# A change to a kernel

A Trainium2 kernel in Tile. Each change is traced through the code before it is run; then its result is given, and at the end why.

## The inputs

From the reference program:

~~~python
D_MODEL = 1024
BATCH = 1
SEQ = 2048
DEPTH = 2
N_MEM = 256
N_MIXERS = 2
N_A = (DEPTH + 1) // 2
N_B = DEPTH // 2
MIX_WIDTH = D_MODEL
MEM_HEADS = 4
MEM_HEAD_DIM = MIX_WIDTH // 4 // MEM_HEADS
MEM_WIDTH = MEM_HEADS * MEM_HEAD_DIM
MIXER_WIDTH = MIX_WIDTH - MEM_WIDTH
GLA_HEADS = 4
GLA_DV = MIXER_WIDTH // GLA_HEADS
GLA_DK = GLA_DV // 2
GLA_HK = GLA_HEADS * GLA_DK
GLA_GATE_RANK = 16
GLA_GATE_TAU = 16.0
GLA_CHUNK = 64
GLA_IN = 2 * GLA_HK + MIXER_WIDTH + GLA_GATE_RANK + MEM_WIDTH + MIX_WIDTH
DIL_GROUPS = ((128, 1), (512, 4), (2048, 16))
DIL_HEADS = 6
DIL_HEAD_DIM = MIXER_WIDTH // DIL_HEADS
DIL_IN = len(DIL_GROUPS) * 3 * MIXER_WIDTH + MEM_WIDTH + MIX_WIDTH
ROPE_THETA = 500000.0
ROPE_DIM = DIL_HEAD_DIM // 4
NORM_EPS = 1e-6
kernel_name = "hybrid_gla_dilated_memxattn"
_drawn_inputs = setup_inputs
def setup_inputs(seed: int = 0) -> dict:
    key = jax.random.key(seed)
    ks = jax.random.split(key, 16)
    f32 = jnp.float32
    nrm = lambda k, shape, scale: jax.random.normal(k, shape, f32) * scale
    return {
        "x": nrm(ks[0], (BATCH, SEQ, D_MODEL), 1.0),
        "mem": nrm(ks[1], (BATCH, N_MEM, D_MODEL), 1.0),
        "mem_norm_w": 1.0 + nrm(ks[2], (D_MODEL,), 0.02),
        "norm_w": 1.0 + nrm(ks[3], (DEPTH, D_MODEL), 0.02),
        "w_memkv": nrm(ks[4], (DEPTH, D_MODEL, 2 * MEM_WIDTH), D_MODEL ** -0.5),
        "w_out": nrm(ks[5], (DEPTH, MIX_WIDTH, D_MODEL), MIX_WIDTH ** -0.5),
        "w_in_a": nrm(ks[6], (N_A, D_MODEL, GLA_IN), D_MODEL ** -0.5),
        "w_gate_up": nrm(ks[7], (N_A, GLA_GATE_RANK, GLA_HK), GLA_GATE_RANK ** -0.5),
        "b_gate": nrm(ks[8], (N_A, GLA_HK), 0.1),
        "gla_norm_w": 1.0 + nrm(ks[9], (N_A, GLA_DV), 0.02),
        "w_in_b": nrm(ks[10], (N_B, D_MODEL, DIL_IN), D_MODEL ** -0.5),
        "final_norm_w": 1.0 + nrm(ks[11], (D_MODEL,), 0.02),
    }
def setup_inputs(seed=0):
    import zlib
    import numpy as np
    out = dict(_drawn_inputs(seed))
    spreads = {}
    factors = {'mem_norm_w': 8.0,
     'norm_w': 3.057,
     'b_gate': 2.872,
     'gla_norm_w': 5.984,
     'final_norm_w': 2.829}
    for name, (base, spread) in spreads.items():
        noise = np.random.default_rng([zlib.crc32(name.encode()), seed]).standard_normal(out[name].shape)
        drawn = base * np.exp(spread * noise) if base else spread * noise
        out[name] = __import__('jax').numpy.asarray(drawn.astype(out[name].dtype))
    for name, factor in factors.items():
        out[name] = (out[name] * factor).astype(out[name].dtype)
    return out
~~~

## The kernel

This version passes the check below. Parts that the changes do not touch are left out, as marked.

~~~python
import math
from contextlib import ExitStack
import concourse.bass as bass
import concourse.tile as tile
from concourse import mybir
F32 = mybir.dt.float32
F32R = mybir.dt.float32r
F16 = mybir.dt.float16
BF16 = mybir.dt.bfloat16
I32 = mybir.dt.int32
AF = mybir.ActivationFunctionType
ALU = mybir.AluOpType
AX = mybir.AxisListType
P = 128
T = 2048
D = 1024
KT = 8
NB = 16
EPS = 1e-6
HA = 4
DK = 96
# ... lines 22 to 28 left out
MANUAL = ("PE", "DVE", "Activation", "Pool")
SUMS_AT = (6, 8, 10, 12, 13, 14)
SWAP = [(i + 16) % 32 for i in range(32)]
def trunk(ctx, tc, a, out):
    nc = tc.nc
    PE, V, A, G, SY = nc.tensor, nc.vector, nc.scalar, nc.gpsimd, nc.sync
    uid = [0]
    def tl(pool, shape, dt, tag):
        uid[0] += 1
        return pool.tile(shape, dt, name=f"{tag}_{uid[0]}", tag=tag)
    def pool(name, bufs=1, side="left", space=None):
        kw = {"space": space} if space is not None else {"side": side}
        return tc.tile_pool(name=name, bufs=bufs, **kw)
    PS = bass.MemoryType.PSUM
    ps_mm = ctx.enter_context(pool("ps_mm", 2, space=PS))
    ps_tr = ctx.enter_context(pool("ps_tr", 2, space=PS))
    ps_g = ctx.enter_context(pool("ps_g", 2, space=PS))
    ps_o = ctx.enter_context(pool("ps_o", 1, space=PS))
    ps_x = ctx.enter_context(pool("ps_x", 1, space=PS))
    dram = ctx.enter_context(pool("dram", 1, space=bass.MemoryType.DRAM))
    cp = ctx.enter_context(pool("const", 1))
    sp = ctx.enter_context(pool("small", 4))
    stg = ctx.enter_context(pool("stg", 1))
    def bank(p_):
        return tl(p_, [P, 512], F32, p_.name)
# ... lines 54 to 58 left out
    ident = cload("ident", [P, P])
    id16 = tl(cp, [P, P], F16, "id16")
    V.tensor_copy(id16, ident)
    ones = tl(cp, [P, P], BF16, "ones")
# ... lines 63 to 65 left out
    def col(n=1):
        ncol[0] += n
        return cols[:, ncol[0] - n:ncol[0]]
    eps = col()
    G.memset(eps, EPS)
    tiny = col()
    G.memset(tiny, 2.0 ** -40)
    lscale = col()
# ... lines 74 to 76 left out
    def bcast_row(ap, n):
        return bass.AP(tensor=ap.tensor, offset=ap.offset, ap=[[0, P], [1, n]])
    def pow2(dst_s, dst_inv, src, lo, target):
        e = tl(sp, [P, 1], F32, "p2e")
        V.tensor_scalar(out=e, in0=src, scalar1=lo, scalar2=None, op0=ALU.max)
        V.tensor_scalar(out=e.bitcast(I32), in0=e.bitcast(I32), scalar1=0x7F800000,
                        scalar2=None, op0=ALU.bitwise_and)
        V.tensor_scalar(out=dst_inv, in0=e, scalar1=1.0 / target, scalar2=None, op0=ALU.mult)
        V.reciprocal(dst_s, dst_inv)
# ... lines 86 to 89 left out
    def norm_scale(raw, junk, cps, dve_sq=False):
        rm = tl(sp, [P, 2], F32, "rm")
# ... lines 92 to 98 left out
        rb = tl(sp, [P, 1], BF16, "rb")
        V.tensor_tensor(out=rb, in0=rm[:, 0:1], in1=rm[:, 1:2], op=ALU.add)
        tot = bank(cps)[:, 0:1]
        PE.matmul(tot, ones, rb, start=True, stop=True)
        s = tl(sp, [P, 1], F32, "ws")
        A.activation(out=s, in_=tot, func=AF.Ln, bias=tiny)
        A.activation(out=s, in_=s, func=AF.Exp, scale=-0.5, bias=lscale)
        V.tensor_scalar(out=s.bitcast(I32), in0=s.bitcast(I32), scalar1=0x7F800000, scalar2=None,
                        op0=ALU.bitwise_and)
        inv = col()
        V.reciprocal(inv, s)
        return s, inv
    def load_w(wt, srcs, n, invh, staging, tag, cps, dve_sq=False):
        raw = tl(staging, [P, KT, n], F32, tag)
        for c0, ap in srcs:
            m = ap.shape[1]
            v = ap.rearrange("(k p) n -> p k n", p=P)
            for k0 in (0, 4):
                SY.dma_start(raw[:, k0:k0 + 4, c0:c0 + m], v[:, k0:k0 + 4, :])
        s, inv = norm_scale(raw, [wt[:, 1, 4 * i:4 * i + 4, :].bitcast(BF16) for i in range(2)], cps, dve_sq)
        for i in range(2):
            ks = slice(4 * i, 4 * i + 4)
            A.activation(out=wt[:, 0, ks], in_=raw[:, ks], func=AF.Copy, scale=s)
            V.scalar_tensor_tensor(out=wt[:, 1, ks], in0=raw[:, ks], scalar=s, in1=wt[:, 0, ks],
                                   op0=ALU.mult, op1=ALU.subtract)
        if invh is not None:
            V.tensor_tensor(out=inv, in0=inv, in1=invh, op=ALU.mult)
        return inv
    def load_w256(ap, invh, wpool, spool=None, cps=None):
        wt = tl(wpool, [P, 2, KT, 256], F16, "w")
# ... lines 129 to 131 left out
        A.activation(out=t, in_=ss, func=AF.Ln, scale=1.0 / dim, bias=eps)
        A.activation(out=t, in_=t, func=AF.Exp, scale=-0.5)
# ... lines 134 to 137 left out
        A.activation(out=j, in_=x, func=AF.Square, accum_out=ss)
        return ss
    def split_T(src, n, emit):
        for k0 in range(0, n, 4):
            k1 = min(k0 + 4, n)
            t = bank(ps_tr)
            for k in range(k0, k1):
                PE.transpose(t[:, (k - k0) * P:(k - k0 + 1) * P], src[:, k * P:(k + 1) * P], ident)
            emit(k0, k1, t[:, :(k1 - k0) * P])
    def split_P(src, n, hl, pt):
        fl = hl.rearrange("p a n -> p (a n)")
        hi, lo = fl[:, :n], fl[:, n:2 * n]
        A.activation(out=hi, in_=src, func=AF.Copy)
# ... lines 151 to 155 left out
        PE.matmul(o, sh, mh, start=first, stop=False)
        PE.matmul(o, sh, ml, start=False, stop=False)
        PE.matmul(o, sl, mh, start=False, stop=last)
# ... lines 159 to 162 left out
    def mem_kv(i, memT, spools):
# ... lines 164 to 169 left out
        for j, w in ((0, wk), (1, wv)):
# ... lines 171 to 176 left out
            rm = tl(sp, [P, 1], BF16, "rb")
            V.tensor_reduce(out=rm, in_=t, axis=AX.X, op=ALU.max, apply_absolute_value=True)
            tot = colsum(rm)
# ... lines 180 to 199 left out
        V.tensor_scalar(out=sc, in0=iq, scalar1=invs[0], scalar2=0.125 / SQ, op0=ALU.mult, op1=ALU.mult)
# ... lines 201 to 206 left out
        A.activation(out=q2[:, :, 0, :], in_=tv, func=AF.Copy, scale=SQ)
        V.scalar_tensor_tensor(out=q2[:, :, 1, :], in0=tv, scalar=SQ, in1=q2[:, :, 0, :], op0=ALU.mult,
                               op1=ALU.subtract)
# ... lines 210 to 240 left out
    def mem_pv(mem, sd, om, po):
# ... lines 242 to 245 left out
        for hh in range(2):
            pth, ptl = ps[hh]
            for jj in range(2):
                j = hh * 2 + jj
                for m in range(2):
                    ts = slice((jj * 2 + m) * P, (jj * 2 + m + 1) * P)
# ... lines 252 to 256 left out
        V.reciprocal(den, den)
        V.tensor_scalar(out=den, in0=den, scalar1=ov, scalar2=None, op0=ALU.mult)
        A.activation(out=om, in_=o[:, 256:512], func=AF.Copy)
        V.tensor_tensor(out=om, in0=o[:, 0:256], in1=om, op=ALU.add)
        omv = om.rearrange("p (h d) -> p h d", h=4)
        V.tensor_tensor(out=omv, in0=omv, in1=den.unsqueeze(2).to_broadcast([P, 4, 64]), op=ALU.mult)
    def silu(ps, n, inv, neg, dst, wk, etag="e"):
        e = tl(wk, [P, 512], F32, etag)
        for c0 in range(0, n, 512 if len(inv) == 1 else 256):
            j = c0 // 256
            w = min(n, 512) if len(inv) == 1 else 256
            V.tensor_scalar(out=e[:, c0:c0 + w], in0=ps[:, c0:c0 + w], scalar1=neg[j], scalar2=87.0,
                            op0=ALU.mult, op1=ALU.min)
        A.activation(out=e[:, :n], in_=e[:, :n], func=AF.Exp)
        A.activation(out=e[:, :n], in_=e[:, :n], func=AF.Ln, bias=one1)
        A.activation(out=e[:, :n], in_=e[:, :n], func=AF.Exp, scale=-1.0)
        for c0 in range(0, n, 512 if len(inv) == 1 else 256):
            j = c0 // 256
            w = min(n, 512) if len(inv) == 1 else 256
            V.scalar_tensor_tensor(out=dst[:, c0:c0 + w], in0=ps[:, c0:c0 + w], scalar=inv[j],
                                   in1=e[:, c0:c0 + w], op0=ALU.mult, op1=ALU.mult)
    def neg_of(inv):
        t = col()
        V.tensor_scalar(out=t, in0=inv, scalar1=-1.0, scalar2=None, op0=ALU.mult)
        return t
    x, w_in_a, w_in_b = a["x"], a["w_in_a"], a["w_in_b"]
    hT_d = [tl(dram, [P, 2, KT, P], F16, f"hTd{b}") for b in range(NB)]
    og_d = [tl(dram, [P, 768], F32, f"ogd{b}") for b in range(NB)]
    x1_d = tl(dram, [T, D], F32, "x1d")
    o_d = [[tl(dram, [P, T], F32, f"od{h}_{g}") for g in range(3)] for h in range(6)]
    st_d = [tl(dram, [2, 3, T], F32, f"std{h}") for h in range(6)]
    f_d = [tl(dram, [4, 3, 512], F32, f"fd{h}") for h in range(6)]
    kv_d = tl(dram, [2, 4, P, 512], F16, "kvd")
    a21_d = tl(dram, [P, 2, 4, T // 2], F16, "a21d")
    s_d = {n: tl(dram, [P, 8, 2, 4, P], F16, n + "d") for n in ("S1", "S2", "S3", "S4")}
    v_d = {(hp, g, i): tl(dram, [P, 4, 2, 4, P], F16, f"vd{hp}_{g}_{i}") for hp in range(3) for g in range(3)
           for i in range(2)}
    sg_d = {h: tl(dram, [P, T], F32, f"sgd{h}") for h in range(8)}
    qm_d = [tl(dram, [P, 4, 512], F16, f"qmd{c}") for c in range(4)]
    br_d = [tl(dram, [P, 4, KT, P], F32, f"brd{c}") for c in range(4)]
    pa_ctx = ctx.enter_context(ExitStack())
    wp = pa_ctx.enter_context(pool("wpa", 5))
    ca = pa_ctx.enter_context(pool("ca", 1))
    sga = pa_ctx.enter_context(pool("sga", 1))
    cn = pa_ctx.enter_context(pool("cn", 1))
    def norm_w_scaled(i, p_, apply=True):
        nwb = tl(p_, [P, D], F32, f"nwb{i}")
        SY.dma_start(nwb, bcast_row(a["norm_w"][i], D))
        m = tl(sp, [P, 1], F32, "rm")
        V.tensor_reduce(out=m, in_=nwb, axis=AX.X, op=ALU.max, apply_absolute_value=True)
        s = tl(sp, [P, 1], F32, "ws")
        inv = col()
        pow2(s, inv, m, 2.0 ** -20, 2.0 ** 9)
        if not apply:
            s0 = col()
            V.tensor_copy(s0, s)
            return nwb, inv, s0
        V.tensor_scalar(out=nwb, in0=nwb, scalar1=s, scalar2=None, op0=ALU.mult)
        return nwb, inv
    with ExitStack() as c1:
        k1 = c1.enter_context(pool("k1", 2, "right"))
        k2 = c1.enter_context(pool("k2", 1, "right"))
        k0 = c1.enter_context(pool("k0", 1, "right"))
        w1 = c1.enter_context(pool("w1", 1, "right"))
        s1 = c1.enter_context(pool("s1", 1, "right"))
        def load_x(b):
# ... lines 323 to 351 stand in the diff
                xts[b + 1] = load_x(b + 1)
            hl = tl(k2, [P, 2, D], F16, "hl")
            ss = tl(sp, [P, 1], F32, "ss")
            A.activation(out=hl[:, 1].bitcast(BF16), in_=xt, func=AF.Square, accum_out=ss)
            yield
            r = rstd_of(ss, 1, D)
            V.scalar_tensor_tensor(out=xt, in0=xt, scalar=r, in1=nw0, op0=ALU.mult, op1=ALU.mult)
            yield
            A.activation(out=hl[:, 0], in_=xt, func=AF.Copy, scale=sh0)
            yield
            V.scalar_tensor_tensor(out=hl[:, 1], in0=xt, scalar=sh0, in1=hl[:, 0], op0=ALU.mult, op1=ALU.subtract)
            hT = tl(k1, [P, 2, KT, P], F16, "hT")
# ... lines 364 to 381 stand in the diff
            SY.dma_start(wraw[r0:r0 + 16, :], a["w_gate_up"])
            if r0 != 32:
                SY.dma_start(wraw[r0 + 16:r0 + 17, :], a["b_gate"])
# ... lines 385 to 395 stand in the diff
            G.memset(t.bitcast(F32), 0.0)
            G.memset(t[:, 16:17].bitcast(F32), 1.0)
            G.memset(t[:, 80:81].bitcast(F32), 1.0)
            gls.append(t)
        tr2 = tl(k0, [P, 2, P], F32, "tr2")
# ... lines 401 to 407 stand in the diff
        cmask = tl(k2, [P, P], I32, "cmask")
        SY.dma_start(cmask, a["cmask"])
        ATs = []
        for i in range(2):
            t = tl(k2, [P, 512], F32, f"AT{i}")
            G.memset(t, 0.0)
# ... lines 414 to 429 stand in the diff
            glT = d["glT"] = tl(k2, [96, P], F32R, "glT")
            V.tensor_copy(glT, t[:96, :P])
        def pre_v(d, j):
            if j == 0:
                d["p1"] = bank(ps_mm)
            o = d["p1"][:, j * 256:(j + 1) * 256]
            proj(o, d["hT"], (wv0, wv1)[j], 0, 256)
# ... lines 437 to 443 stand in the diff
            la = d["la"] = tl(k2, [P, 384], F32, "la")
            A.activation(out=la, in_=z[:, :384], func=AF.Abs)
            A.activation(out=la, in_=la, func=AF.Exp, scale=-1.0)
            A.activation(out=la, in_=la, func=AF.Ln, bias=one1)
            V.scalar_tensor_tensor(out=la, in0=z[:, :384], scalar=0.0, in1=la, op0=ALU.min,
                                   op1=ALU.subtract)
        def pre_la(d):
            d["lah"] = tl(k2, [P, 384], F32R, "lah")
            d["lal"] = tl(k2, [P, 384], F32R, "lal")
            A.activation(out=d["lah"], in_=d["la"], func=AF.Copy)
            V.tensor_tensor(out=d["lal"], in0=d["la"], in1=d["lah"].bitcast(F32), op=ALU.subtract)
        def pre_eb(d):
            bb = bank(ps_g)
            PE.matmul(bb[:, :384], tri, d["lah"], start=True, stop=False)
            PE.matmul(bb[:, :384], tri, d["lal"], start=False, stop=True)
            for nm, sg_ in (("enb", -1.0), ("eb", 1.0)):
                d[nm] = tl(k1, [P, 384], F32, nm)
                A.activation(out=d[nm], in_=bb[:, :384], func=AF.Exp, scale=sg_)
        def pre_elb(d):
            br = bank(ps_g)
            PE.matmul(br[:, :384], rev, d["lah"], start=True, stop=False)
            PE.matmul(br[:, :384], rev, d["lal"], start=False, stop=True)
            for h in range(HA):
                PE.matmul(br[:DK, 384 + 2 * h:386 + 2 * h], d["la"][:, h * DK:(h + 1) * DK], ind, start=True,
                          stop=True)
            d["elb"] = tl(k1, [P, 384], F32, "elb")
            d["dec"] = tl(k1, [DK, 8], F32, "dec")
            A.activation(out=d["elb"], in_=br[:, :384], func=AF.Exp)
            A.activation(out=d["dec"], in_=br[:DK, 384:392], func=AF.Exp)
        def scaled(dst, ps, inv):
            V.scalar_tensor_tensor(out=dst, in0=ps, scalar=inv, in1=dst, op0=ALU.mult, op1=ALU.mult)
        def pre_k(d):
# ... lines 476 to 490 stand in the diff
            scaled(d["eb"][:, 0:256], d["p3"][:, 0:256], iqs[:, 0:1])
        def heads(t):
            return t.rearrange("p (h n) -> p h n", h=HA)
        def gla_T(d):
            d0 = d["dec"].rearrange("p (h c) -> p h c", c=2)[:, :, 0:1].to_broadcast([DK, HA, P])
            t = bank(ps_tr)
            for h in range(HA):
                PE.transpose(t[:DK, h * P:(h + 1) * P], d["enb"][:, h * DK:(h + 1) * DK], ident)
            kT = d["kT"] = tl(k1, [DK, 512], F32, "kT")
            A.activation(out=kT, in_=t[:DK, :], func=AF.Copy)
            t = bank(ps_tr)
            for h in range(HA):
                PE.transpose(t[:DK, h * P:(h + 1) * P], d["eb"][:, h * DK:(h + 1) * DK], ident)
            qT = d["qT"] = tl(k1, [DK, 512], F32, "qT")
            A.activation(out=qT, in_=t[:DK, :], func=AF.Copy)
            qs = d["qs"] = tl(k1, [DK, 512], F32, "qs")
            V.tensor_tensor(out=heads(qs), in0=heads(t[:DK, :]), in1=d0, op=ALU.mult)
        def gla_A(d):
            am = bank(ps_g)
            for h in range(HA):
                hs_ = slice(h * P, (h + 1) * P)
                PE.matmul(am[:, hs_], d["kT"][:, hs_], d["qT"][:, hs_], start=True, stop=True)
            AT = d["AT"] = ATs[d["b"] % 2]
            V.copy_predicated(heads(AT), cmask.unsqueeze(1).to_broadcast([P, HA, P]), heads(am))
        def gla_o(d, S):
            v, elb, dec, AT, qs = (d[k] for k in ("v", "elb", "dec", "AT", "qs"))
            ob = d["ob"] = [bank(ps_o), bank(ps_x)]
            for h in range(HA):
                o = ob[h // 2][:, (h % 2) * DV:(h % 2 + 1) * DV]
                PE.matmul(o, AT[:, h * P:(h + 1) * P], v[:, h * DV:(h + 1) * DV], start=True, stop=False)
                PE.matmul(o, qs[:, h * P:(h + 1) * P], S[:, h, :], start=False, stop=True)
            Sn = tl(k1, [DK, HA, DV], F32, "S")
            for hp in range(2):
                t = bank(ps_g)
                for h in (2 * hp, 2 * hp + 1):
                    PE.matmul(t[:DK, (h % 2) * DV:(h % 2 + 1) * DV], elb[:, h * DK:(h + 1) * DK],
                              v[:, h * DV:(h + 1) * DV], start=True, stop=True)
                for h in (2 * hp, 2 * hp + 1):
                    V.scalar_tensor_tensor(out=Sn[:, h, :], in0=S[:, h, :], scalar=dec[:, 2 * h + 1:2 * h + 2],
                                           in1=t[:DK, (h % 2) * DV:(h % 2 + 1) * DV], op0=ALU.mult, op1=ALU.add)
            d["ss"] = tl(sp, [P, 4], F32, "ss4")
            oj = tl(k2, [P, DV], BF16, "oj")
            for h in range(HA):
                A.activation(out=oj, in_=ob[h // 2][:, (h % 2) * DV:(h % 2 + 1) * DV], func=AF.Square,
                             accum_out=d["ss"][:, h:h + 1])
            return Sn
        def gla_out(d):
            r4 = rstd_of(d["ss"], 4, DV)
            og = tl(k1, [P, 768], F32, "og")
            for h in range(HA):
                V.scalar_tensor_tensor(out=og[:, h * DV:(h + 1) * DV],
                                       in0=d["ob"][h // 2][:, (h % 2) * DV:(h % 2 + 1) * DV],
                                       scalar=r4[:, h:h + 1], in1=gnw, op0=ALU.mult, op1=ALU.mult)
            SY.dma_start(og_d[d["b"]], og)
        def mem_rows():
            mnw = tl(wp, [P, D], F32, "w")
            SY.dma_start(mnw, bcast_row(a["mem_norm_w"], D))
            mts = tl(sga, [P, 2, D], F32, "stg")
            for m in range(2):
                SY.dma_start(mts[:, m, :], a["mem"][m * P:(m + 1) * P, :])
            yield
            rs = []
            for m in range(2):
                ss = tl(sp, [P, 1], F32, "ss")
                A.activation(out=memT[:, 0:2].bitcast(BF16), in_=mts[:, m, :], func=AF.Square, accum_out=ss)
                yield
                rs.append(rstd_of(ss, 1, D))
            for m in range(2):
# ... lines 559 to 561 left out
                for k0_ in (0, 4):
# ... lines 563 to 565 left out
                    V.tensor_copy(memT[:, k0_:k0_ + 4, m * P:(m + 1) * P], t.rearrange("p (k n) -> p k n", n=P))
                    yield
        def mem_load(i):
            ws_ = []
            for j, sp_ in enumerate((stg, sga)):
                w = tl(sp_, [P, KT, 256], F32, "stg")
                SY.dma_start(w, a["w_memkv"][i, :, j * 256:(j + 1) * 256].rearrange("(k p) n -> p k n", p=P))
                ws_.append(w)
            return ws_
        def mem_steps(i, ws_, kv):
            invs = kvi[i]
            for j, w in enumerate(ws_):
                t = bank(ps_mm)
                for m in range(2):
                    for k in range(KT):
                        ms = slice(m * P, (m + 1) * P)
                        PE.matmul(t[:, m * 256:(m + 1) * 256], w[:, k, ms] if j == 0 else memT[:, k, ms],
                                  memT[:, k, :] if j == 0 else w[:, k, :], start=k == 0, stop=k == KT - 1)
                rm = tl(sp, [P, 1], BF16, "rb")
                V.tensor_reduce(out=rm, in_=t, axis=AX.X, op=ALU.max, apply_absolute_value=True)
                yield
                tot = colsum(rm)
                s = tl(sp, [P, 1], F32, "ws")
                inv = col()
                pow2(s, inv, tot, 2.0 ** -40, 2.0 ** 13)
                invs.append(inv)
                A.activation(out=kv[:, 2 * j, :], in_=t, func=AF.Copy, scale=s)
                V.scalar_tensor_tensor(out=kv[:, 2 * j + 1, :], in0=t, scalar=s, in1=kv[:, 2 * j, :],
                                       op0=ALU.mult, op1=ALU.subtract)
                yield
            SY.dma_start(kv_d[i].rearrange("j p n -> p j n"), kv)
        def w2_load(x):
            c0 = 1552 if x == 0 else 1808 + (x - 1) * 256
            raw = tl((stg, sga)[x % 2], [P, KT, 256], F32, "stg")
            v = w_in_a[:, c0:c0 + 256].rearrange("(k p) n -> p k n", p=P)
            for k0_ in (0, 4):
                SY.dma_start(raw[:, k0_:k0_ + 4, :], v[:, k0_:k0_ + 4, :])
            return raw
        def w2_steps(raw):
            wt = tl(wp, [P, 2, KT, 256], F16, "w")
            rm = tl(sp, [P, 2], F32, "rm")
            for i in range(2):
                ks = slice(4 * i, 4 * i + 4)
                A.activation(out=wt[:, 1, ks].bitcast(BF16), in_=raw[:, ks], func=AF.Square,
                             accum_out=rm[:, i:i + 1])
                yield
            rb = tl(sp, [P, 1], BF16, "rb")
            V.tensor_tensor(out=rb, in0=rm[:, 0:1], in1=rm[:, 1:2], op=ALU.add)
            yield
            tot = colsum(rb)
            s = tl(sp, [P, 1], F32, "ws")
            A.activation(out=s, in_=tot, func=AF.Ln, bias=tiny)
            A.activation(out=s, in_=s, func=AF.Exp, scale=-0.5, bias=lscale)
            V.tensor_scalar(out=s.bitcast(I32), in0=s.bitcast(I32), scalar1=0x7F800000, scalar2=None,
                            op0=ALU.bitwise_and)
            inv = col()
            V.reciprocal(inv, s)
            V.tensor_tensor(out=inv, in0=inv, in1=invh0, op=ALU.mult)
            yield
            for i in range(2):
                ks = slice(4 * i, 4 * i + 4)
                A.activation(out=wt[:, 0, ks], in_=raw[:, ks], func=AF.Copy, scale=s)
                yield
                V.scalar_tensor_tensor(out=wt[:, 1, ks], in0=raw[:, ks], scalar=s, in1=wt[:, 0, ks],
                                       op0=ALU.mult, op1=ALU.subtract)
            w2.append((wt, inv))
        blk = [dict(b=b) for b in range(NB)]
# ... lines 633 to 658 stand in the diff
        xts[2] = load_x(2)
        for _ in ga_steps(2):
            pass
        memT = tl(s1, [P, KT, NMEM], F32, "stg")
        kvi = [[], []]
        act = []
        def tick(k=1):
            for _ in range(k):
                if act:
                    if next(act[0], 0) is not None:
                        act.pop(0)
        c1.enter_context(tc.manual_schedule(engines={getattr(mybir.EngineType, e_) for e_ in MANUAL}))
        kvr = w2r = None
        for b in range(NB):
            n = blk_hT(b + 2) if b + 2 < NB else None
            m = blk[b + 1] if b + 1 < NB else None
            if b + 3 < NB:
                act.insert(0, ga_steps(b + 3))
            if b == 0:
                act.append(mem_rows())
            if b in (2, 11):
                kvr = mem_load(b // 11)
            if b == 3:
                kvs = mem_steps(0, kvr, tl(wp, [P, 4, 512], F16, "w"))
            if w2r is not None:
                act.append(w2_steps(w2r))
            w2r = w2_load(b - 5) if 5 <= b < 10 else None
            S = gla_o(blk[b], S)
            if b in (4, 5, NB - 1):
                next(kvs)
            if n:
                pre_gl(n)
            gla_out(blk[b])
            if n:
                pre_v(n, 0)
                pre_glT(n)
                tick(2)
                pre_v(n, 1)
                pre_z(n)
                pre_v_out(n)
            else:
                if b == NB - 2:
                    kvs = mem_steps(1, kvr, tl(k1, [P, 4, 512], F16, "x"))
                next(kvs)
# ... lines 703 to 705 left out
            if n:
                pre_la(n)
# ... lines 708 to 711 left out
            if n:
                pre_qk(n)
                tick(2)
                pre_eb(n)
                pre_k_out(n, "enb")
                pre_q(n)
                tick(2)
                pre_elb(n)
                pre_k_out(n, "elb")
                pre_qk_out(n)
                pre_q_out(n)
            if b in (3, 4):
                next(kvs)
# ... lines 725 to 733 left out
    with ExitStack() as c2:
        wo_p = c2.enter_context(pool("wo", 1, "right"))
        k1 = c2.enter_context(pool("a2k1", 2, "right"))
# ... lines 737 to 741 left out
        V.tensor_scalar(out=bmix, in0=bmix, scalar1=14.0, scalar2=None, op0=ALU.mult)
        bv = tl(sp, [P, 1], F32, "rm")
        V.tensor_scalar(out=bv, in0=kvi[0][1], scalar1=2.0 ** 14, scalar2=None, op0=ALU.mult)
        V.tensor_tensor(out=bmix, in0=bv, in1=bmix, op=ALU.max)
        mhs = ((stg, "stg"), (sga, "stg"))
        def a2_q(b):
            hT = tl(k1, [P, 2, KT, P], F16, "hT")
# ... lines 749 to 770 left out
        def a2_branch(b, om, sg, st):
# ... lines 772 to 784 left out
            def emit(k0, k1_, t):
                hi = bT[:, 0, k0:k1_, :].rearrange("p k n -> p (k n)")
                A.activation(out=hi, in_=t, func=AF.Copy)
                V.tensor_tensor(out=bT[:, 1, k0:k1_, :].rearrange("p k n -> p (k n)"), in0=t, in1=hi,
                                op=ALU.subtract)
            split_T(sg, KT, emit)
            return bT
        def a2_out(b, bT, it):
            cj = tl(sp, [P, 4], F32, "cj")
            V.tensor_scalar(out=cj, in0=iwo, scalar1=it, scalar2=None, op0=ALU.mult)
            xt = tl(k1, [P, D], F32, "x")
# ... lines 796 to 806 left out
        def a2_h2(b, xt):
# ... lines 808 to 817 left out
            def emit(k0, k1_, t):
                tv = t.rearrange("p (k n) -> p k n", n=P)
                hi = h2T[:, 0, k0:k1_, b * P:(b + 1) * P]
                A.activation(out=hi, in_=tv, func=AF.Copy)
                V.tensor_tensor(out=h2T[:, 1, k0:k1_, b * P:(b + 1) * P], in0=tv, in1=hi, op=ALU.subtract)
# ... lines 823 to 854 left out
        hT, om = a2_q(0)
        for j in range(4):
            wt = tl(wo_p, [P, 2, KT, 256], F16, f"wo{j}")
# ... lines 858 to 866 left out
        xt = None
        for b in range(NB):
            bT = a2_branch(b, om, gt[0], gt[1])
            it = gt[2]
            if b + 1 < NB:
                hT, om = a2_q(b + 1)
# ... lines 873 to 878 left out
            xt = xo
# ... lines 880 to 896 left out
    wp = c3.enter_context(pool("wpb", 6))
# ... lines 898 to 908 left out
        for k0 in (0, 4):
            SY.dma_start(d["raw"][:, k0:k0 + 4, j * P:(j + 1) * P], v[:, k0:k0 + 4, :])
    def pair_sq(d):
        d["w"] = [tl(wp, [P, 2, KT, P], F16, "w") for _ in range(d["m"])]
        d["rm"] = tl(sp, [P, 2], F32, "rm")
        for j in range(d["m"]):
            A.activation(out=d["w"][j][:, 1].bitcast(BF16), in_=d["raw"][:, :, j * P:(j + 1) * P], func=AF.Square,
                         accum_out=d["rm"][:, j:j + 1])
    def pair_sum(d, cps, common=False):
        n = d["n"] = 1 if common else d["m"]
        rb = tl(sp, [P, n], BF16, f"rb{n}")
        if common:
            V.tensor_tensor(out=rb, in0=d["rm"][:, 0:1], in1=d["rm"][:, 1:2], op=ALU.add)
        else:
            V.tensor_copy(rb, d["rm"][:, 0:n])
        tot = bank(cps)[:, 0:n]
        PE.matmul(tot, ones, rb, start=True, stop=True)
        d["sc"] = tl(sp, [P, n], F32, f"ws{n}")
        A.activation(out=d["sc"], in_=tot, func=AF.Ln, bias=tiny)
        A.activation(out=d["sc"], in_=d["sc"], func=AF.Exp, scale=-0.5, bias=lscale)
    def pair_scale(d):
        n, m, s = d["n"], d["m"], d["sc"]
        V.tensor_scalar(out=s.bitcast(I32), in0=s.bitcast(I32), scalar1=0x7F800000, scalar2=None,
                        op0=ALU.bitwise_and)
        inv = col(n)
        V.reciprocal(inv, s)
        V.tensor_scalar(out=inv, in0=inv, scalar1=invh1, scalar2=None, op0=ALU.mult)
# ... lines 936 to 942 left out
        A.activation(out=d["w"][j][:, 0], in_=d["raw"][:, :, j * P:(j + 1) * P], func=AF.Copy, scale=d["s"][j])
    def pair_lo(d, j):
        w = d["w"][j]
        V.scalar_tensor_tensor(out=w[:, 1], in0=d["raw"][:, :, j * P:(j + 1) * P], scalar=d["s"][j], in1=w[:, 0],
                               op0=ALU.mult, op1=ALU.subtract)
# ... lines 948 to 963 left out
    with ExitStack() as cv:
        cv.enter_context(tc.manual_schedule(engines={mybir.EngineType.PE}))
# ... lines 966 to 1004 left out
        COMBOS = ("B11", "T2", "T1", "T3", "B21", "T4", "B22")
        def set_raw(c0):
            raw = tl(stg, [P, KT, 256], F32, "stg")
# ... lines 1008 to 1016 left out
            V.tensor_tensor(out=d["inv"], in0=d["inv"], in1=invh1, op=ALU.mult)
# ... lines 1018 to 1031 left out
        def sblock(w, cc, sc, side, done):
            ops = {"A11": (0, 0), "A12": (0, 1), "A22": (1, 1), "S3": (1, 0)}
            def product(i, an):
                o = mm_bank()
                wt = w[COMBOS[i]]
# ... lines 1037 to 1069 left out
        def out_v(u, h, c, t):
            g = u[1]
            vh = tl(vv_, [P, 2, 512], F16, "vh")
            hi, lo = fold(vh[:, 0], g), fold(vh[:, 1], g)
# ... lines 1074 to 1137 left out
            V.scalar_tensor_tensor(out=sg, in0=t, scalar=wg4["inv"][0], in1=e, op0=ALU.mult, op1=ALU.mult)
# ... lines 1139 to 1178 left out
        after = None
        for n, (kind, key, c0) in enumerate(sets):
            if kind == "v":
                fsc[key] = col()
                V.tensor_scalar(out=fsc[key], in0=cur["inv"], scalar1=1.0 / SQ, scalar2=None, op0=ALU.mult)
# ... lines 1184 to 1228 left out
    c4.enter_context(tc.manual_schedule(engines={mybir.EngineType.PE}))
# ... lines 1230 to 1248 left out
    def evac(t, j, c, g, dst, X):
        r0 = 64 * (c // 2) + 32 * j
        A.activation(out=X[r0:r0 + 32, :], in_=t[0:32, :], func=AF.Copy)
        hi = gdst(dst[:, 0, :], g, c)
        A.activation(out=hi, in_=perm(t, g), func=AF.Copy, scale=SQ)
        V.scalar_tensor_tensor(out=gdst(dst[:, 1, :], g, c), in0=perm(t, g), scalar=SQ, in1=hi, op0=ALU.mult,
                               op1=ALU.subtract)
# ... lines 1256 to 1260 left out
        V.tensor_tensor(out=X, in0=X, in1=rope[0][:, cs], op=ALU.mult)
        return W
    def rope_b(g, X, W):
        V.tensor_tensor(out=W, in0=X, in1=W, op=ALU.add)
        A.activation(out=fold(X.bitcast(F16)[:, 0:512], g), in_=perm(W, g), func=AF.Copy, scale=SQ)
    def rope_c(c, g, dsts, X, W):
        hl = X.bitcast(F16).rearrange("p (a n) -> p a n", a=2)
        hi, lo = fold(hl[:, 0], g), fold(hl[:, 1], g)
        V.scalar_tensor_tensor(out=lo, in0=perm(W, g), scalar=SQ, in1=hi, op0=ALU.mult, op1=ALU.subtract)
# ... lines 1270 to 1274 left out
    def att_scores(hd, step, mid=None):
# ... lines 1276 to 1288 left out
        ws = []
        at = 0
        slots = []
        for jj, j in enumerate(js):
# ... lines 1293 to 1296 left out
            ks = slice((j + 1 - w) * P, (j + 1) * P)
# ... lines 1298 to 1300 left out
        at = 0
# ... lines 1302 to 1306 left out
        V.tensor_scalar(out=st[:, jc:jc + 2], in0=mx, scalar1=nsc, scalar2=LSP, op0=ALU.mult, op1=ALU.add)
        if mid:
            mid()
        at = 0
        for jj, j in enumerate(js):
            p_ = pm[:, at:at + ws[jj] * P]
            at += ws[jj] * P
            A.activation(out=p_, in_=p_, func=AF.Exp, scale=sc, bias=st[:, jc + jj:jc + jj + 1],
                         accum_out=st[:, ns + jc + jj:ns + jc + jj + 1])
# ... lines 1316 to 1370 left out
    def prep_load(h, c=None):
        n = P if c is None else 32
        l0 = 0 if c is None else 32 * c
        nm = tl(gk, [16, 3, P], F32, "nm")[:, :, 0:n]
# ... lines 1375 to 1378 left out
    def prep_mix(d):
        h, c, n, nm, dn = d
        mn = tl(gk, [16, P], F32, "mn")[:, 0:n]
        V.tensor_tensor(out=mn, in0=nm[:, 0, :], in1=nm[:, 1, :], op=ALU.min)
        V.tensor_tensor(out=mn, in0=mn, in1=nm[:, 2, :], op=ALU.min)
        for g in range(3):
            V.tensor_tensor(out=nm[:, g, :], in0=mn, in1=nm[:, g, :], op=ALU.subtract)
        A.activation(out=nm, in_=nm, func=AF.Exp)
        return h, c, n, nm, dn, mn
    def prep_out(h, c, n, nm, dn, mn):
        V.tensor_tensor(out=dn, in0=dn, in1=nm, op=ALU.mult)
        V.tensor_tensor(out=mn, in0=dn[:, 0, :], in1=dn[:, 1, :], op=ALU.add)
        V.tensor_tensor(out=mn, in0=mn, in1=dn[:, 2, :], op=ALU.add)
# ... lines 1392 to 1422 left out
        V.tensor_tensor(out=fb[:, 0], in0=o0.rearrange("p (l q) -> p q l", q=16),
                        in1=fb[:, 0], op=ALU.mult)
# ... lines 1425 to 1431 left out
        V.tensor_tensor(out=acc, in0=acc, in1=fb[:, 2], op=ALU.add)
        V.tensor_tensor(out=acc, in0=acc, in1=fb[:, 1], op=ALU.add)
        sv = sg.rearrange("p (l q) -> p q l", q=16)
        V.tensor_tensor(out=sv, in0=acc, in1=sv, op=ALU.mult)
# ... lines 1436 to 1489 left out
    with ExitStack() as c5:
        c5.enter_context(tc.manual_schedule(engines={getattr(mybir.EngineType, e_) for e_ in MANUAL}))
        chunk = None
        for s in range(NS):
            n, e = divmod(s, 8)
            def mid():
                if chunk:
                    evac(*chunk)
# ... lines 1498 to 1579 left out
    xts = []
# ... lines 1581 to 1590 left out
    def w_split(x, j, kh):
        ks = slice(4 * kh, 4 * kh + 4)
# ... lines 1593 to 1616 left out
    def load_x(p_):
        fs.setdefault(p_, dict(p=p_, t={})).update(x=xts[p_ % 4], ss=tl(sp, [P, 4], F32, "ss4"), n=0, e=tl(pk, [P, D], BF16, "pm"))
        SY.dma_start(fs[p_]["x"], x1v[p_])
# ... lines 1620 to 1641 left out
    def f_fin(d, parts):
# ... lines 1643 to 1645 left out
        ts = slice(d["p"] % 4 * P, (d["p"] % 4 + 1) * P)
# ... lines 1647 to 1651 left out
        A.activation(out=d["e"][:, cs], in_=d["x"][:, cs], func=AF.Square,
                     accum_out=d["ss"][:, d["n"]:d["n"] + 1])
        d["n"] += 1
    def f_end(d, w=D):
        tot = tl(sp, [P, 1], F32, "ss")
        V.tensor_reduce(out=tot, in_=d["ss"][:, :d["n"]], axis=AX.X, op=ALU.add)
        r = rstd_of(tot, 1, D)
        xt = d["x"]
# ... lines 1660 to 1822 left out
~~~

## The check

Each version is built for the chip and then run in the instruction-level simulator with its race detector on. The run must end, and the outputs must be finite and agree with the reference within bounds. A version can fail by a data race, a semaphore race, a deadlock, NaN or inf, wrong values, a read of memory that it has not written, or a refusal by the build. The simulator fills memory that was never written with NaN and refuses most reads of bytes that still belong to an earlier tile. Tile gives a tile its slot at its first write; tiles of one tag take their slots in the order in which the code first writes them, while other ready work may be reordered; a deadlock over slots is found when the kernel is built.

## Change 1, to the kernel above

~~~diff
--- before.py
+++ after.py
@@ -323,29 +323,86 @@
             xt = tl(k1, [P, D], F32, "x")
             SY.dma_start(xt, x[b * P:(b + 1) * P, :])
             return xt
-        def lw1(c0, n, spool, tag="stg"):
-            wt = tl(w1, [P, 2, KT, n], F16, f"w1_{c0}")
-            return wt, load_w(wt, [(0, w_in_a[:, c0:c0 + n])], n, invh0, spool, tag, ps_x, c0 != 1280)
-        xts = {0: load_x(0)}
-        nw0, invh0, sh0 = norm_w_scaled(0, k0, False)
-        def ga(b):
+        def ga_head(b, mid=None):
             xt = xts.pop(b)
-            if b > 0 and b + 1 < NB:
-                xts[b + 1] = load_x(b + 1)
             hl = tl(k2, [P, 2, D], F16, "hl")
             ss = tl(sp, [P, 1], F32, "ss")
             A.activation(out=hl[:, 1].bitcast(BF16), in_=xt, func=AF.Square, accum_out=ss)
             r = rstd_of(ss, 1, D)
+            if mid:
+                mid()
             V.scalar_tensor_tensor(out=xt, in0=xt, scalar=r, in1=nw0, op0=ALU.mult, op1=ALU.mult)
+            yield
             hT = tl(k1, [P, 2, KT, P], F16, "hT")
-            def emit(k0, k1_, t):
-                hi = hT[:, 0, k0:k1_, :].rearrange("p k n -> p (k n)")
-                A.activation(out=hi, in_=t, func=AF.Copy, scale=sh0)
-                V.scalar_tensor_tensor(out=hT[:, 1, k0:k1_, :].rearrange("p k n -> p (k n)"), in0=t,
-                                       scalar=sh0, in1=hi, op0=ALU.mult, op1=ALU.subtract)
-            split_T(xt, KT, emit)
+            ts = []
+            for k0_ in (0, 4):
+                t = bank(ps_tr)
+                for k in range(k0_, k0_ + 4):
+                    PE.transpose(t[:, (k - k0_) * P:(k - k0_ + 1) * P], xt[:, k * P:(k + 1) * P], ident)
+                ts.append(t)
+            his = [hT[:, 0, k0_:k0_ + 4, :].rearrange("p k n -> p (k n)") for k0_ in (0, 4)]
+            los = [hT[:, 1, k0_:k0_ + 4, :].rearrange("p k n -> p (k n)") for k0_ in (0, 4)]
+            A.activation(out=his[0], in_=ts[0], func=AF.Copy, scale=sh0)
+            yield
+            V.scalar_tensor_tensor(out=los[0], in0=ts[0], scalar=sh0, in1=his[0], op0=ALU.mult, op1=ALU.subtract)
+            A.activation(out=his[1], in_=ts[1], func=AF.Copy, scale=sh0)
+            yield
+            V.scalar_tensor_tensor(out=los[1], in0=ts[1], scalar=sh0, in1=his[1], op0=ALU.mult, op1=ALU.subtract)
             SY.dma_start(hT_d[b], hT)
-            return hT
+            hTs[b] = hT
+        def lw1_raw(c0, n, spool, tag="stg"):
+            raw = tl(spool, [P, KT, n], F32, tag)
+            v = w_in_a[:, c0:c0 + n].rearrange("(k p) n -> p k n", p=P)
+            for k0_ in (0, 4):
+                SY.dma_start(raw[:, k0_:k0_ + 4, :], v[:, k0_:k0_ + 4, :])
+            return dict(raw=raw, wt=tl(w1, [P, 2, KT, n], F16, f"w1_{c0}"))
+        def lw1_sq(d):
+            raw, wt = d["raw"], d["wt"]
+            rm = d["rm"] = tl(sp, [P, 2], F32, "rm")
+            A.activation(out=wt[:, 1, 0:4].bitcast(BF16), in_=raw[:, 0:4], func=AF.Square, accum_out=rm[:, 0:1])
+            V.tensor_tensor_reduce(out=wt[:, 1, 4:8].bitcast(BF16), in0=raw[:, 4:8], in1=raw[:, 4:8], scale=1.0,
+                                   scalar=0.0, op0=ALU.mult, op1=ALU.add, accum_out=rm[:, 1:2])
+        def lw1_sum(d):
+            rb = tl(sp, [P, 1], BF16, "rb")
+            V.tensor_tensor(out=rb, in0=d["rm"][:, 0:1], in1=d["rm"][:, 1:2], op=ALU.add)
+            tot = bank(ps_x)[:, 0:1]
+            PE.matmul(tot, ones, rb, start=True, stop=True)
+            s = d["s"] = tl(sp, [P, 1], F32, "ws")
+            A.activation(out=s, in_=tot, func=AF.Ln, bias=tiny)
+            A.activation(out=s, in_=s, func=AF.Exp, scale=-0.5, bias=lscale)
+        def lw1_scale(d):
+            s = d["s"]
+            V.tensor_scalar(out=s.bitcast(I32), in0=s.bitcast(I32), scalar1=0x7F800000, scalar2=None,
+                            op0=ALU.bitwise_and)
+            d["inv"] = col()
+            V.reciprocal(d["inv"], s)
+            V.tensor_tensor(out=d["inv"], in0=d["inv"], in1=invh0, op=ALU.mult)
+        def lw1_hi(d, i):
+            ks = slice(4 * i, 4 * i + 4)
+            A.activation(out=d["wt"][:, 0, ks], in_=d["raw"][:, ks], func=AF.Copy, scale=d["s"])
+        def lw1_lo(d, i):
+            ks = slice(4 * i, 4 * i + 4)
+            V.scalar_tensor_tensor(out=d["wt"][:, 1, ks], in0=d["raw"][:, ks], scalar=d["s"], in1=d["wt"][:, 0, ks],
+                                   op0=ALU.mult, op1=ALU.subtract)
+        def lw1_steps(d):
+            lw1_sq(d)
+            yield
+            lw1_sum(d)
+            lw1_scale(d)
+            yield
+            for i in range(2):
+                lw1_hi(d, i)
+                lw1_lo(d, i)
+                if i == 0:
+                    yield
+        hTs, xts = {}, {0: load_x(0)}
+        nw0 = tl(k0, [P, D], F32, "nwb0")
+        SY.dma_start(nw0, bcast_row(a["norm_w"][0], D))
+        d2 = lw1_raw(1280, 272, s1)
+        xts[1] = load_x(1)
+        nmx = tl(sp, [P, 1], F32, "rm")
+        nws = tl(sp, [P, 1], F32, "ws")
+        invh0, sh0 = col(), col()
         def ga_steps(b):
             xt = xts.pop(b)
             if b + 1 < NB:
@@ -364,18 +421,6 @@
             SY.dma_start_transpose(hT.rearrange("p a k n -> p (a k) n"), hl.rearrange("p a n -> p (a n)"))
             SY.dma_start(hT_d[b], hT)
             hTs[b] = hT
-        wv2, iv2 = lw1(1280, 272, s1)
-        hTs = {0: ga(0)}
-        xts[1] = load_x(1)
-        hTs[1] = ga(1)
-        wv0, iv0 = lw1(768, 256, stg)
-        wv1, iv1 = lw1(1024, 256, sga)
-        wk1, ik1 = lw1(512, 256, wp, "w")
-        wqk, iqk = lw1(256, 256, wp, "w")
-        wq0, iq0 = lw1(0, 256, wp, "w")
-        iqs = col(2)
-        for j, i_ in ((0, iq0), (1, iqk)):
-            V.tensor_scalar(out=iqs[:, j:j + 1], in0=i_, scalar1=DK ** -0.5, scalar2=None, op0=ALU.mult)
         wraw = tl(k0, [96, 384], F32, "wraw")
         G.memset(wraw, 0.0)
         for r0 in (0, 32, 64):
@@ -385,11 +430,14 @@
         gnw = tl(k2, [P, DV], F32, "gnw")
         SY.dma_start(gnw, bcast_row(a["gla_norm_w"][0], DV))
         bmix = col()
-        V.tensor_reduce(out=bmix, in_=gnw, axis=AX.X, op=ALU.max, apply_absolute_value=True)
+        def setup_g():
+            V.tensor_reduce(out=bmix, in_=gnw, axis=AX.X, op=ALU.max, apply_absolute_value=True)
         wgu = tl(k0, [96, 384], F32R, "wgu")
-        A.activation(out=wgu, in_=wraw, func=AF.Copy)
-        V.tensor_tensor(out=wgu[64:96, :], in0=wraw[64:96, :], in1=wgu[64:96, :].bitcast(F32),
-                        op=ALU.subtract)
+        def setup_w():
+            A.activation(out=wgu, in_=wraw, func=AF.Copy)
+            V.tensor_tensor(out=wgu[64:96, :], in0=wraw[64:96, :], in1=wgu[64:96, :].bitcast(F32),
+                            op=ALU.subtract)
+            V.tensor_copy(tr3, tr2)
         gls = []
         for i in range(2):
             t = tl(k0, [P, 96], F32R, f"gl{i}")
@@ -401,7 +449,6 @@
         SY.dma_start(tr2[:, 0], a["tri"])
         SY.dma_start(tr2[:, 1], a["rev"])
         tr3 = tl(k0, [P, 2, P], F32R, "tr3")
-        V.tensor_copy(tr3, tr2)
         tri, rev = tr3[:, 0], tr3[:, 1]
         ind = tl(k0, [P, 2], F32, "ind")
         SY.dma_start(ind, a["ind"])
@@ -414,16 +461,19 @@
             ATs.append(t)
         S = tl(k1, [DK, HA, DV], F32, "S")
         G.memset(S, 0.0)
+        d0, d1 = lw1_raw(768, 256, stg), lw1_raw(1024, 256, sga)
+        dk, dqk, dq = (lw1_raw(c0, 256, wp, "w") for c0 in (512, 256, 0))
+        wv2, wv0, wv1, wk1, wqk, wq0 = (d["wt"] for d in (d2, d0, d1, dk, dqk, dq))
         def pre_gl(d):
             v = d["v"] = tl(k1, [P, 768], F32, "v")
             p0 = bank(ps_mm)
             proj(p0[:, :272], d["hT"], wv2, 0, 272)
             gl = d["gl"] = gls[d["b"] % 2]
-            A.activation(out=gl[:, 0:16], in_=p0[:, 256:272], func=AF.Copy, scale=iv2)
-            V.scalar_tensor_tensor(out=gl[:, 32:48], in0=p0[:, 256:272], scalar=iv2,
+            A.activation(out=gl[:, 0:16], in_=p0[:, 256:272], func=AF.Copy, scale=d2["inv"])
+            V.scalar_tensor_tensor(out=gl[:, 32:48], in0=p0[:, 256:272], scalar=d2["inv"],
                                    in1=gl[:, 0:16].bitcast(F32), op0=ALU.mult, op1=ALU.subtract)
             V.tensor_copy(gl[:, 64:80], gl[:, 0:16].bitcast(F32))
-            A.activation(out=v[:, 512:768], in_=p0[:, :256], func=AF.Copy, scale=iv2)
+            A.activation(out=v[:, 512:768], in_=p0[:, :256], func=AF.Copy, scale=d2["inv"])
         def pre_glT(d):
             t = bank(ps_tr)
             PE.transpose(t[:96, :P], d["gl"].bitcast(F32), ident)
@@ -437,7 +487,7 @@
         def pre_v_out(d):
             for j in range(2):
                 A.activation(out=d["v"][:, j * 256:(j + 1) * 256], in_=d["p1"][:, j * 256:(j + 1) * 256],
-                             func=AF.Copy, scale=(iv0, iv1)[j])
+                             func=AF.Copy, scale=(d0, d1)[j]["inv"])
         def pre_z(d):
             z = bank(ps_g)
             PE.matmul(z[:, :384], d["glT"], wgu, start=True, stop=True)
@@ -476,15 +526,15 @@
             d["p2"] = bank(ps_mm)
             proj(d["p2"][:, 0:256], d["hT"], wk1, 0, 256)
         def pre_k_out(d, nm):
-            scaled(d[nm][:, 128:384], d["p2"][:, 0:256], ik1)
+            scaled(d[nm][:, 128:384], d["p2"][:, 0:256], dk["inv"])
         def pre_qk(d):
             d["p3"] = bank(ps_mm)
             proj(d["p3"][:, 256:512], d["hT"], wqk, 0, 256)
         def pre_qk_out(d):
             p3 = d["p3"]
-            scaled(d["enb"][:, 0:128], p3[:, 384:512], iqk)
+            scaled(d["enb"][:, 0:128], p3[:, 384:512], dqk["inv"])
             scaled(d["eb"][:, 256:384], p3[:, 256:384], iqs[:, 1:2])
-            scaled(d["elb"][:, 0:128], p3[:, 384:512], iqk)
+            scaled(d["elb"][:, 0:128], p3[:, 384:512], dqk["inv"])
         def pre_q(d):
             proj(d["p3"][:, 0:256], d["hT"], wq0, 0, 256)
         def pre_q_out(d):
@@ -633,26 +683,79 @@
         def blk_hT(b):
             blk[b]["hT"] = hTs.pop(b)
             return blk[b]
-        for b in range(2):
-            pre_gl(blk_hT(b))
-            pre_glT(blk[b])
-            pre_z(blk[b])
-            pre_la(blk[b])
-            pre_eb(blk[b])
-            pre_elb(blk[b])
-        for b in range(2):
-            for j in range(2):
-                pre_v(blk[b], j)
-            pre_v_out(blk[b])
+        start = ExitStack()
+        start.enter_context(tc.manual_schedule(engines={getattr(mybir.EngineType, e_) for e_ in MANUAL}))
+        wst = []
+        def wn(k=1):
+            for _ in range(k):
+                if wst:
+                    if next(wst[0], 0) is not None:
+                        wst.pop(0)
+        def nw_max():
+            V.tensor_reduce(out=nmx, in_=nw0, axis=AX.X, op=ALU.max, apply_absolute_value=True)
+        g0, g1 = ga_head(0, nw_max), ga_head(1)
+        next(g0)
+        pow2(nws, invh0, nmx, 2.0 ** -20, 2.0 ** 9)
+        V.tensor_copy(sh0, nws)
+        lw1_sq(d2)
+        next(g0)
+        lw1_sum(d2)
+        next(g0)
+        lw1_scale(d2)
+        lw1_hi(d2, 0)
+        next(g0, 0)
+        lw1_lo(d2, 0)
+        lw1_hi(d2, 1)
+        lw1_lo(d2, 1)
+        next(g1)
+        wst.append(lw1_steps(d0))
+        wn()
+        pre_gl(blk_hT(0))
+        setup_w()
+        next(g1)
+        next(g1)
+        next(g1, 0)
+        pre_glT(blk[0])
+        pre_z(blk[0])
+        wn()
+        pre_gl(blk_hT(1))
+        pre_la(blk[0])
+        wn(2)
+        pre_eb(blk[0])
+        pre_v(blk[0], 0)
+        wst += [lw1_steps(d1), lw1_steps(dk), lw1_steps(dqk), lw1_steps(dq)]
+        wn(2)
+        pre_glT(blk[1])
+        pre_elb(blk[0])
+        pre_z(blk[1])
+        wn(2)
+        pre_v(blk[0], 1)
+        pre_la(blk[1])
+        pre_v_out(blk[0])
+        wn(2)
+        pre_v(blk[1], 0)
+        pre_eb(blk[1])
+        wn(2)
+        pre_v(blk[1], 1)
+        setup_g()
+        pre_v_out(blk[1])
+        wn(2)
+        pre_elb(blk[1])
         for b in range(2):
             pre_k(blk[b])
+            wn(2)
             for nm in ("enb", "elb"):
                 pre_k_out(blk[b], nm)
+        wn(20)
+        iqs = col(2)
+        for j, i_ in ((0, dq["inv"]), (1, dqk["inv"])):
+            V.tensor_scalar(out=iqs[:, j:j + 1], in0=i_, scalar1=DK ** -0.5, scalar2=None, op0=ALU.mult)
         for b in range(2):
             pre_qk(blk[b])
             pre_q(blk[b])
             pre_qk_out(blk[b])
             pre_q_out(blk[b])
+        start.close()
         w2, wo = [], []
         gla_T(blk[0])
         gla_A(blk[0])
~~~

### Trace

1. Hunks in order.
- Hunk 1 drops `lw1`, `ga` and the `norm_w_scaled(0, k0, False)` call. It adds `ga_head` (tags "hl", "ss", "hT", two `ps_tr` banks), `lw1_raw/sq/sum/scale/hi/lo/steps` (tags "rm", "rb", "ws", `ps_x`, `w1_{c0}`), `nw0`, `nmx`, `nws`, and the columns `invh0, sh0`.
- Hunk 2 removes the eager `lw1` calls, `ga(0)`, `ga(1)` and `iqs`.
- Hunks 3 and 4 move the `bmix`, `wgu` and `tr3` writes into `setup_g` and `setup_w`.
- Hunk 5 adds the raw loads d0, d1 (`stg`, `sga`) and dk, dqk, dq (`wp`, "w").
- Hunks 5 to 7 replace scale names by `d*["inv"]`.
- Hunk 8 replaces the two-block prologue by a hand-ordered sequence under `manual_schedule` on PE, DVE, Activation and Pool.

2. Do the generator counts fit? `ga_head` has three yields. g0 gets `next(g0)` three times, then `next(g0, 0)`, which runs `los[1]`, the DMA and `hTs[0] = hT`. g1 gets one, two, then `next(g1, 0)`. `blk_hT(0)` comes after g0 ends and `blk_hT(1)` after g1 ends, so both pops find their key.

3. `wn` by hand. A yield returns None and the item stays; exhaustion returns 0 and pops. `lw1_steps` takes four calls: sq; sum+scale; hi0+lo0; hi1+lo1 and end.
- d0: the first `wn()`, then `wn()` after `pre_z(blk[0])`, then `wn(2)` finishes it. `pre_v(blk[0], 0)` follows, so wv0 is whole.
- d1: `wn(2)` before `pre_glT(blk[1])`, `wn(2)` before `pre_v(blk[0], 1)`. Whole.
- dk: `wn(2)` before `pre_v(blk[1], 0)` and `wn(2)` before `pre_v(blk[1], 1)`. Whole before `pre_k`.
- dqk: `wn(2)` before `pre_elb(blk[1])`, then the first `wn(2)` in the `pre_k` loop. Whole.
- dq: second `wn(2)` in that loop, then `wn(20)` finishes; the empty-list test absorbs the remaining calls.
`iqs` is formed next, then `pre_qk` and `pre_q`. Every `inv` exists before `pre_v_out`, `pre_k_out` or `pre_qk_out` reads it.

4. Is `sh0` or `invh0` read unwritten? In `next(g0)` number one, `mid` writes `nmx`, and the following STT reads only `xt`, `r` and `nw0`. Then `pow2(nws, invh0, nmx, ...)` writes `invh0` as `dst_inv` and `nws` as `dst_s`, and `V.tensor_copy(sh0, nws)` follows. The first `scale=sh0` is in `next(g0)` number two, and `lw1_scale(d2)` reads `invh0` later. The argument order and limits match those in `norm_w_scaled`, whose call was removed. Closed.

5. `pre_gl(blk_hT(0))` reads wv2 in both halves. `lw1_hi(d2, 0)`, `lw1_lo(d2, 0)`, `lw1_hi(d2, 1)` and `lw1_lo(d2, 1)` all stand before it. The squares leave junk in `wt[:, 1]`, which both lo writes cover fully: ks 0:4 and 4:8. No BF16 junk survives.

6. Deferred constants: outside `setup_w`, `wgu` is first read in `pre_z(blk[0])` and `tri`/`rev` in `pre_eb` and `pre_elb`; `setup_w()` runs before all three. `bmix` is written by `setup_g()` and printed reads are in the second phase. The views `tr3[:, 0]` taken before the write only name the tile; the slot comes at the write.

7. Can in-order engines deadlock on single-slot tags in `k2`? A cycle needs a new tile's first write placed before the old tile's last access.
- "hl": g0's is touched only by the first Square; g1's Square is later.
- "glT": z(0)'s matmul precedes `pre_glT(blk[1])`.
- "la": the last read of la(0) is the `ind` matmul in `pre_elb(blk[0])`, directly before `pre_z(blk[1])`, which writes la(1). The order is right; swapping those two would block.
- "lah"/"lal": also last read in `pre_elb(blk[0])`, with `pre_la(blk[1])` later.

8. Two-slot tags: "x" holds x0 and x1, and `load_x(2)` is after both heads. "hT" holds hT0 and hT1, whose last reads are in `pre_q`; `ga_steps(2)` allocates later. "v", "enb", "eb", "elb", "dec" hold one each for blocks 0 and 1.

9. PSUM rotation.
- `ps_mm`: p0(0), p0(1), p1(0), p1(1), p2(0), p2(1), p3(0), p3(1). p1(0) takes p0(0)'s slot, already evacuated in `pre_gl`. p1(1) takes p0(1)'s. p2(0) needs p1(0) free: `pre_v_out(blk[0])` is earlier. p2(1) needs p1(1) free: `pre_v_out(blk[1])` is earlier. p3(0) follows p2(0)'s readers.
- `ps_g`: z0, bb0, br0, z1, bb1, br1, each read out before the second one after it is written.
- `ps_tr`: two banks for g0; g1's pair is first written after `los[1]` of g0. `pre_glT(blk[0])` follows all of g1.
- `ps_x`: one bank per `lw1_sum`, read by the Ln activation in that same function. No other `ps_x` tile intervenes.

10. Does the split of `pre_v(blk[0], 0)` and `pre_v(blk[0], 1)` lose sums? The second group's start clears the bank's written bits, but the Trainium skill's PSUM page says data stays and only a later accumulate is affected. Group 0 is closed by then, so nothing accumulates onto it again.

11. `sp` has four slots. "ws": nws, s of d2, d0, d1, dk, dqk, dq. Each dies at its own hi1/lo1, and the next sum is after that, so at most one of the weight scales is live. "rm": nmx dies at `pow2`; each `rm` dies at its `lw1_sum`. "rb" is immediate.

12. Operands: `V.tensor_tensor_reduce` reads one F32 SBUF tile twice, starts in the same quadrant, and writes BF16 junk in SBUF with an F32 accumulator. Shape for d2 is [P,4,272] on all three operands. Whether `norm_scale` used the same form stands in lines left out; nothing in the printed rules forbids it. `accum_out=rm[:, 1:2]` and `rm[:, 0:1]` fill both columns before `lw1_sum` adds them.

13. Space and columns: tags and shapes are the former ones. Columns still number two for the norm, six `inv`, two `iqs` and `bmix`. No growth.

14. DMA side: raws for d2, d0, d1 and the three "w" tiles (three of five slots) wait for no later compute. `memT` reuses the `s1` "stg" slot only in `mem_rows`, after d2's last read. `mts` in `sga` likewise follows d1. Late-bound names d0, d1, d2, dk, dqk, dq are not rebound in printed trunk code; `d0` in `gla_T` is local there.

15. Weighing: the arithmetic is unchanged, only order and engine. The riskiest access is the single-slot `la` under fixed order, closed by `pre_elb(blk[0])` standing before `pre_z(blk[1])`. The remaining risk lies in the builder's handling of the second manual region and in unseen lines. The forecast is that the version will pass.

Verdict before the run: it passes the check (chance of passing: 88 in 100).

### Result

The version passed the check.

## Why change 1 passed

A near version deadlocked:

~~~text
DeadlockException: Deadlock detected!
Tile stg_252_1075 (needed by I-1076, InstDMACopy from kernel.py::599) is waiting for a slot of tag 'stg' of pool 'sga' (bufs=1); all of that tag's slots are held by stg_129_271.
Tile stg_305_1453 (needed by I-1454, InstDMACopy from kernel.py::621) is waiting for a slot of tag 'stg' of pool 'stg' (bufs=1); all of that tag's slots are held by stg_127_267.
Tile ps_tr_157_391 (needed by I-392, InstMatmult from kernel.py::478) is waiting for a slot of tag 'ps_tr' of pool 'ps_tr' (bufs=2); all of that tag's slots are held by ps_tr_155_380, ps_tr_156_385.
[cut]
~~~

From that version to this one:

~~~diff
--- before.py
+++ after.py
@@ -394,5 +394,6 @@
                 lw1_hi(d, i)
                 lw1_lo(d, i)
-                yield
+                if i == 0:
+                    yield
         hTs, xts = {}, {0: load_x(0)}
         nw0 = tl(k0, [P, D], F32, "nwb0")
@@ -713,7 +714,7 @@
         setup_w()
         next(g1)
-        pre_glT(blk[0])
         next(g1)
         next(g1, 0)
+        pre_glT(blk[0])
         pre_z(blk[0])
         wn()
~~~

The tightest place is tag `ps_tr`, which has two slots. The second `next(g1)` fills both with `ts[0]` and `ts[1]` and issues only `A.activation(out=his[0]...)`. Their last readers, the two `los` writes on DVE, come in the two calls after it. This version puts `pre_glT(blk[0])` after `next(g1, 0)`, so both banks are already drained in issue order.

The near version had it straight after the second `next(g1)`. Its transpose needs a third bank, its `V.tensor_copy(glT, t[:96, :P])` waits for that transpose, and `los[0]`, which would free a bank, stands behind that copy in the fixed DVE order. The message reports this: `ps_tr_157_391` waits while `ps_tr_155_380` and `ps_tr_156_385` hold both slots; these are likely g1's pair. The two `stg` waits are likely downstream, since the raw tiles cannot be released once the engines stop.

The other hunk matters too. With a final yield each list needs five `wn` calls, so after the second `wn(2)` following `wst +=`, d1 has reached only `hi`/`lo` of i = 0, and `pre_v(blk[0], 1)` would read the unfilled half of `wv1` (not run). The rule comes from the message and the code's order.

On a chip. No chip run of this version is shown, and a pass in the simulator leaves that open.

The trace in hindsight. Step 9 decided it: "`pre_glT(blk[0])` follows all of g1" is the fact that the near run confirms. Step 3's four-call count also recounts correctly.

Step 7 is false in "swapping those two would block". With `pre_z(blk[1])` first, PE issues the z1 matmul and then the `rev` and `ind` matmuls. None of these waits for la(1), br0 takes bb0's drained slot, and la(0) is freed (not run).

Step 15 therefore names the wrong riskiest access: it says "single-slot `la`", whereas the tightest is the two-slot `ps_tr`. Step 12 rests on left-out lines for `norm_scale`. The pass settles its doubt about the `V.tensor_tensor_reduce` form for build and simulator only, and step 15's doubt about the second manual region.

To carry over. When generator steps are interleaved by hand under `manual_schedule`, count the live tiles of each PSUM tag at every yield, and check that a new tile's reader is not queued on an engine ahead of the read that frees its slot. Also count the `next` calls against the yields before each consumer.
